# A change to a kernel

A Trainium2 kernel in raw Bass. Each change is traced through the code before it is run; then its result is given, and at the end why.

## The inputs

From the reference program:

~~~python
D_MODEL = 1024
BATCH = 1
SEQ = 256
DEPTH = 2
DEC_BATCH = 8
DEC_SEQ = 4
PAST_LEN = 1024
PAGE_SIZE = 128
N_MIXERS = 2
N_RET_LAYERS = (DEPTH + 1) // 2
N_MOBA_LAYERS = DEPTH // 2
RET_HEADS = 4
RET_DK = 256
RET_DV = 512
RET_CHUNK = 128
RET_QK = RET_HEADS * RET_DK
RET_V = RET_HEADS * RET_DV
MOBA_HEADS = 8
MOBA_DH = 128
MOBA_W = MOBA_HEADS * MOBA_DH
MOBA_BLOCK = 256
MOBA_TOPK = 3
MOBA_QBLK = 16
EPS = 1e-6
NEG = -1e30
kernel_name = "retnet_moba_hybrid_step"
_drawn_inputs = setup_inputs
def setup_inputs(seed: int = 0) -> dict:
    key = jax.random.key(seed)
    ks = jax.random.split(key, 20)
    n_pages = PAST_LEN // PAGE_SIZE
    used = DEC_BATCH * n_pages
    n_pool = used + max(1, used // 4)
    f32 = jnp.float32
    D = D_MODEL
    nrm = lambda k, shape, s: jax.random.normal(k, shape, f32) * s
    page_table = jax.random.permutation(ks[0], n_pool)[:used].reshape(DEC_BATCH, n_pages).astype(jnp.int32)
    return {
        "x_prompt": nrm(ks[1], (BATCH, SEQ, D), 1.0),
        "x_sample": nrm(ks[2], (DEC_BATCH, DEC_SEQ, D), 1.0),
        "c_prompt": nrm(ks[3], (BATCH, D), 1.0),
        "c_sample": nrm(ks[4], (DEC_BATCH, D), 1.0),
        "state_ret": nrm(ks[5], (N_RET_LAYERS, DEC_BATCH, RET_HEADS, RET_DK, RET_DV), 0.1),
        "cache_k": nrm(ks[6], (N_MOBA_LAYERS, n_pool, PAGE_SIZE, MOBA_HEADS, MOBA_DH), 1.0),
        "cache_v": nrm(ks[7], (N_MOBA_LAYERS, n_pool, PAGE_SIZE, MOBA_HEADS, MOBA_DH), 1.0),
        "page_table": page_table,
        "norm_g": 1.0 + nrm(ks[8], (DEPTH, D), 0.02),
        "w_ada": nrm(ks[9], (DEPTH, D, 3 * D), 0.5 * D ** -0.5),
        "b_ada": nrm(ks[10], (DEPTH, 3 * D), 0.02),
        "w_ret_in": nrm(ks[11], (N_RET_LAYERS, D, 2 * RET_QK + 2 * RET_V), D ** -0.5),
        "ret_gn_g": 1.0 + nrm(ks[12], (N_RET_LAYERS, RET_HEADS, RET_DV), 0.02),
        "w_ret_out": nrm(ks[13], (N_RET_LAYERS, RET_V, D), RET_V ** -0.5),
        "w_moba_in": nrm(ks[14], (N_MOBA_LAYERS, D, 4 * MOBA_W), D ** -0.5),
        "moba_q_g": 1.0 + nrm(ks[15], (N_MOBA_LAYERS, MOBA_DH), 0.02),
        "moba_k_g": 1.0 + nrm(ks[16], (N_MOBA_LAYERS, MOBA_DH), 0.02),
        "w_moba_out": nrm(ks[17], (N_MOBA_LAYERS, MOBA_W, D), MOBA_W ** -0.5),
    }
def setup_inputs(seed=0):
    import zlib
    import numpy as np
    out = dict(_drawn_inputs(seed))
    spreads = {}
    factors = {}
    for name, (base, spread) in spreads.items():
        noise = np.random.default_rng([zlib.crc32(name.encode()), seed]).standard_normal(out[name].shape)
        drawn = base * np.exp(spread * noise) if base else spread * noise
        out[name] = __import__('jax').numpy.asarray(drawn.astype(out[name].dtype))
    for name, factor in factors.items():
        out[name] = (out[name] * factor).astype(out[name].dtype)
    return out
~~~

## The kernel

This version passes the check below. Parts that the changes do not touch are left out, as marked.

~~~python
from contextlib import ExitStack
import numpy as np
import concourse.bass as bass
from concourse import mybir
F32 = mybir.dt.float32
F32R = mybir.dt.float32r
I32 = mybir.dt.int32
ALU = mybir.AluOpType
ACT = mybir.ActivationFunctionType
AX_X = mybir.AxisListType.X
P = 128
D = 1024
KT = D // P
CH = 512
NP = 256
NS = 8
TS = 4
ROWS = NP + NS * TS
RH, DK, DV = 4, 256, 512
MH, DH = 8, 128
PAGES = 8
PAST = PAGES * P
EPS = 1e-6
NEG = -1e30
RING = 4
ADA_FIRST, ADA_GATE = (2, 3, 0, 1), (4, 5)
RET_VT = RH * DV // P
CONSTS_FIRST = [("ident", P), ("rep", P), ("pick_prompt", P), ("pick_seq", P), ("eps", 1)]
CONSTS = CONSTS_FIRST + [
# ... lines 30 to 32 left out
def const_columns():
    at, out = 0, {}
    for name, n in CONSTS:
        out[name] = (at, n)
        at += n
    return out, at
# ... lines 39 to 42 left out
    def put(name, a):
        at, n = where[name]
        t[:, at:at + n] = np.asarray(a, np.float64).reshape(P, n)
# ... lines 46 to 80 left out
ADA_AT = {RH - 1: [(0, c) for c in ADA_GATE]}
G_AFTER = 3
SPLIT = [("ret", h, b) for h in range(RH) for b in range(3)] + [("moba", c, 0) for c in range(6)]
LOW_BY = {u: "vector" if u[0] == "ret" and u[2] else "gpsimd" for u in SPLIT}
LOW_LAG = 2
# ... lines 86 to 111 left out
    def use(label, bank):
        plan[label] = (bank, count[bank])
        count[bank] += 1
    def misc(label):
        use(label, 6 + turn["misc"] % 2)
        turn["misc"] += 1
    def pair(a, b):
        k = 2 * (turn["pair"] % 2)
        turn["pair"] += 1
        use(a, k)
        use(b, k + 1)
    def project(tag):
        use(("part",) + tag, 4)
        pair(("row",) + tag + (0,), ("row",) + tag + (1,))
        use(("row",) + tag + (2,), 5)
    def ada(layer, chunks):
        for c in chunks:
            use(("part", "ada", layer, c), 4)
            pair(("mod", layer, c, 0), ("mod", layer, c, 1))
    def turn_h(layer):
        for n in range(3):
            misc(("hT", layer, n, 0))
            misc(("hT", layer, n, 1))
# ... lines 135 to 138 left out
    def new(h, s):
        misc(("new", h, s, 0))
        misc(("new", h, s, 1))
# ... lines 142 to 173 left out
    def turn_rows(which):
        for n in range(2):
            misc(("pT", which, n, 0))
            misc(("pT", which, n, 1))
# ... lines 178 to 183 left out
    def prompt_values(h):
        use(("pP", h), 1)
        use(("pO", h), 2)
    def g_chunk(c, tiles):
        for n in tiles:
            if n == 0:
                use(("part", "moba", c), 4)
            use(("row", "moba", c, n), 3 * n)
            if n == 1:
                use(("row", "moba", c, 2), 5)
# ... lines 194 to 224 left out
def build(nc, t):
# ... lines 226 to 234 left out
    with ExitStack() as ctx:
        def sem(name):
            return ctx.enter_context(nc.semaphore(name))
        def sb(name, shape, dt=F32):
            return ctx.enter_context(nc.sbuf_tensor(name, shape, dt))
# ... lines 240 to 242 left out
        X = sb("x_rows", [P, 3, D])
# ... lines 244 to 263 left out
        def place(spec):
            at, out = 0, {}
            for name, shape in spec:
                n = int(np.prod(shape))
                v = arena[:, at:at + n]
                if len(shape) == 2:
                    v = v.rearrange("p (a b) -> p a b", a=shape[0])
                if len(shape) == 3:
                    v = v.rearrange("p (a b c) -> p a b c", a=shape[0], b=shape[1])
                out[name] = v
                at += n
            return out, at
        def rounded(name, shape, at):
            return nc.alloc_sbuf_tensor_at(name, [P] + list(shape), F32R, offset=at)
        def in_arena(spec, name):
            return arena_at + 4 * sum(int(np.prod(sh)) for _, sh in spec[:[x for x, _ in spec].index(name)])
        L0, _ = place(spec0)
        kM = rounded("keys_by_sequence", (NS, DK), in_arena(spec0, "kM"))
        kmix = rounded("key_parts", (DK,), in_arena(spec0, "kmix"))
        vmix = rounded("value_parts", (DV,), in_arena(spec0, "vmix"))
        h_high = rounded("h_high", (KT, ROWS), hT_at)
        w_low = rounded("weights_low", (RING, KT, CH), ring_at)
        w_high = [rounded("weights_high_0", (KT, CH), mod_at),
                  rounded("weights_high_1", (KT, CH), in_arena(spec1, "G") - 4 * 3 * D)]
        h_low = [rounded("h_low_0", (KT, NP), mod_at + 4 * 4 * D),
                 rounded("h_low_1", (KT, NP), in_arena(spec1, "G") + 4 * D)]
        L1, end1 = place(spec1)
        h_rows = arena[:, 0:3 * D].rearrange("p (a b) -> p a b", a=3)
        c_rows = L0["kM"].rearrange("p a b -> p (a b)")[:, 0:D]
        row_qk = L1["kt"].rearrange("p a b -> p (a b)")[:, 0:6 * D].rearrange(
            "p (w n c) -> p w n c", w=2, n=3)
        squares = arena[:, end1 - 9 * P:end1 - 9 * P + CH]
        gains = arena[:, end1 - 2 * DH:end1].rearrange("p (a b) -> p a b", a=2)
        GT = norm_b[:, 0:MH * 32].rearrange("p (a b) -> p a b", a=MH)
        oT = norm_b[:, 256:512].rearrange("p (a b) -> p a b", a=MH)
        py = [L1["py"], norm_b[:, 512:768].rearrange("p (a b) -> p a b", a=2)]
        kbT = norm_b[:, :].rearrange("p (a b) -> p a b", b=32)
        soft = cT[:, :, :].rearrange("p a b -> p (a b)")
        pqT = mod[:, 0, :, :].rearrange("p a b -> p (a b)").rearrange("p (h t) -> p h t", h=MH)
        pkT = mod[:, 1, :, :].rearrange("p a b -> p (a b)").rearrange("p (h t) -> p h t", h=MH)
        w_last = L1["kt"].rearrange("p a b -> p (a b)")[:, 0:KT * CH].rearrange(
            "p (k n) -> p k n", k=KT)
        pyT = pqT
        bank = [ctx.enter_context(nc.psum_tensor(f"bank{b}", [P, CH], F32)) for b in range(8)]
        def const(name, pattern=None, **kw):
            at, n = cols[name]
            v = consts[:, at:at + n]
            return v.rearrange(pattern, **kw) if pattern else v
        ident = const("ident")
        SUMSQ, ROOT, RSTD, MEANVAR, SD, RSD = 0, 3, 6, 10, 16, 19
        MS, MSD, RMS4, BN = 24, 28, 32, 36
        PNEG, PSUM, PRS = 42, 44, 46
        DEN, RDEN, PICK, LOW, TOPT, TIE = 48, 49, 50, 52, 53, 54
        PEN, BMAX, MAXB, BIAS, SUMS, DENS = 58, 62, 66, 68, 74, 80
        def st(at, n=1):
            return stat[:, at:at + n]
        landed = [sem(f"landed{i}") for i in range(RING)]
        full = [sem(f"bank_full{b}") for b in range(8)]
        free = [sem(f"bank_read{b}") for b in range(8)]
        half_used = sem("half_used")
        consts_in, x_in, c_in, gn_in, gains_in, pages_in = (
            sem(n) for n in ("consts_in", "x_in", "c_in", "gn_in", "gains_in", "pages_in"))
        bias_in, tables_in = sem("bias_in"), sem("tables_in")
        norm_in = [sem(f"norm_in{i}") for i in range(2)]
        k_parts, v_parts = sem("k_parts"), sem("v_parts")
        psum_zeroed, pool_zeroed, c_silu = sem("psum_zeroed"), sem("pool_zeroed"), sem("c_silu")
        sumsq, root, dve_step, h_ready = sem("sumsq"), sem("root"), sem("dve_step"), sem("h_ready")
        kM_ready, gate_ready, sT_ready = (sem(n) for n in ("kM_ready", "gate_ready", "sT_ready"))
        state_new = sem("state_new")
        state_out = [sem(f"state_out{i}") for i in range(2 * RH)]
        var_ready, sd_ready, y_ready, x_done = (sem(n) for n in ("var_ready", "sd_ready", "y_ready", "x_done"))
        sq_ready, ms_ready, msd_ready, qk_rows = (sem(n) for n in ("sq_ready", "ms_ready", "msd_ready", "qk_rows"))
        yTs_ready = sem("yTs_ready")
        h_high_ready, high_ready, high_used = sem("h_high_ready"), sem("high_ready"), sem("high_used")
        low_ready = {e: sem("low_ready_" + e) for e in ("vector", "gpsimd")}
        h_joined = sem("h_joined")
        w_last_in, y_out = sem("w_last_in"), sem("y_out")
        v_half_used = sem("v_half_used")
        qb_ready, qd_ready, kt_ready, new_k_ready = (
            sem(n) for n in ("qb_ready", "qd_ready", "kt_ready", "new_k_ready"))
        bias_ready, P_ready, px_ready, pP_ready, pr_ready, py_ready = (
            sem(n) for n in ("bias_ready", "P_ready", "px_ready", "pP_ready", "pr_ready", "py_ready"))
        prompt_state_out, k_out, rows_out = sem("prompt_state_out"), sem("k_out"), sem("rows_out")
        def wait_full(eng, label):
            b, n = plan[label]
            eng.wait_ge(full[b], n + 1)
            return bank[b]
        def wait_read(eng, label):
            b, n = plan[label]
            eng.wait_ge(free[b], n + 1)
        def wait_unit(eng, u):
            n = unit_at[u]
            eng.wait_ge(landed[n % RING], landed_at[n])
            return ring[:, n % RING, :]
        def sealed(ins, label):
            ins.then_inc(full[plan[label][0]], 1)
        def read_out(ins, label):
            ins.then_inc(free[plan[label][0]], 1)
        def state_slot(h, s):
            return ring[:, unit_at[("state", h, s // 4)] % RING, :].rearrange(
                "p (s k v) -> p s k v", s=4, k=2)[:, s % 4, :, :]
        def split_at(u):
            n = SPLIT.index(u)
            return n, sum(LOW_BY[x] == LOW_BY[u] for x in SPLIT[:n])
        def low_weights(eng, tensor_tensor, u):
            n, m = split_at(u)
            tag = u if u[0] == "ret" else u[:2]
            high = w_high[u[0] == "moba"]
            wait_full(eng, ("part",) + tag)
            slot = unit_at[u] % RING
            for k in range(KT):
                eng.wait_ge(high_ready, 4 * n + k // 2 + 1)
                tensor_tensor(w_low[:, slot, k, :], ring[:, slot, k * CH:(k + 1) * CH], high[:, k, :].bitcast(F32),
                              ALU.subtract).then_inc(low_ready[LOW_BY[u]], 1)
        block = ctx.enter_context(nc.Block())
        @block.sync
        def _(sp):
            def released(n):
                kind, a, b = units[n]
                if kind == "ada":
                    wait_full(sp, ("part", "ada", a, b))
                elif kind == "ret":
                    wait_full(sp, ("row", "ret", a, b, 1))
                elif kind == "rout" and b == 0:
                    sp.wait_ge(half_used, a + 1)
                elif kind in ("rout", "moba"):
                    wait_full(sp, ("row", kind, a, 1))
                elif kind == "state":
                    for s in range(4 * b, 4 * b + 4):
                        sp.wait_ge(state_new, NS * a + s + 1)
                        sp.dma_start(t["state_sample"][0, s, a].rearrange("(k p) v -> p k v", p=P),
                                     state_slot(a, s)).then_inc(state_out[2 * a + b], 16)
                    sp.wait_ge(state_out[2 * a + b], 64)
                elif kind == "k":
                    sp.wait_ge(kt_ready, 8 * a + 4 * b + 4)
                elif kind == "v" and b == 0:
                    sp.wait_ge(v_half_used, a + 1)
                elif kind == "v":
                    wait_full(sp, ("PV", a))
            xs = t["x_sample"].rearrange("b s d -> (b s) d")
            first = sum(n for _, n in CONSTS_FIRST)
            sp.dma_start(consts[:, 0:first], t["consts"][:, 0:first]).then_inc(consts_in, 16)
            page = {}
            for n, (kind, a, b) in enumerate(units):
                if n == 1:
                    sp.wait_ge(pool_zeroed, 2)
                    sp.dma_start(c_rows[0:1, :], t["c_prompt"]).then_inc(c_in, 16)
                    sp.dma_start(c_rows[1:1 + NS, :], t["c_sample"]).then_inc(c_in, 16)
                    sp.dma_start(bias_ada[0:12, :], t["b_ada"].rearrange("l (c n) -> (l c) n", c=6)).then_inc(bias_in, 16)
                    sp.dma_start(norm_b[:, :], t["norm_g"][0:1, :].partition_broadcast(P)).then_inc(norm_in[0], 16)
                if n == len(ADA_FIRST):
                    sp.dma_start(consts[:, first:], t["consts"][:, first:]).then_inc(tables_in, 16)
                if n == 3:
                    sp.dma_start(X[:, 0:2, :], t["x_prompt"][0].rearrange("(n p) d -> p n d", p=P)).then_inc(x_in, 16)
                    for i in range(4):
                        sp.dma_start(X[32 * i:32 * i + 32, 2, :], xs).then_inc(x_in, 16)
                if n >= RING:
                    released(n - RING)
                slot, got = ring[:, n % RING, :], landed[n % RING]
                w = slot.rearrange("p (k n) -> p k n", k=KT)
                if kind == "ada":
                    src = t["w_ada"][a].rearrange("(k p) n -> p k n", p=P)
                    sp.dma_start(w, src[:, :, b * CH:(b + 1) * CH]).then_inc(got, 16)
                elif kind == "ret":
                    src = t["w_ret_in"][0].rearrange("(k p) n -> p k n", p=P)
                    if b == 0:
                        sp.dma_start(w[:, :, 0:DK], src[:, :, a * DK:(a + 1) * DK]).then_inc(got, 16)
                        at = RH * DK + a * DK
                        sp.dma_start(w[:, :, DK:2 * DK], src[:, :, at:at + DK]).then_inc(got, 16)
                    else:
                        at = 2 * RH * DK + (b - 1) * RH * DV + a * DV
                        sp.dma_start(w, src[:, :, at:at + DV]).then_inc(got, 16)
                elif kind == "state":
                    for s in range(4 * b, 4 * b + 4):
                        sp.dma_start(state_slot(a, s), t["state_ret"][0, s, a].rearrange("(k p) v -> p k v", p=P)
                                     ).then_inc(got, 16)
                elif kind == "rout":
                    src = t["w_ret_out"][0, b * D:(b + 1) * D].rearrange("(k p) n -> p k n", p=P)
                    sp.dma_start(w, src[:, :, a * CH:(a + 1) * CH]).then_inc(got, 16)
                elif kind in ("moba", "mout"):
                    src = t["w_moba_in" if kind == "moba" else "w_moba_out"][0].rearrange("(k p) n -> p k n", p=P)
                    sp.dma_start(w, src[:, :, a * CH:(a + 1) * CH]).then_inc(got, 16)
                elif kind == "k":
                    if a == 0 and b == 0:
                        sp.dma_start(ptab[:, :], t["page_table"].rearrange("(o b) n -> o (b n)", o=1)
                                     ).then_inc(pages_in, 16)
                        sp.wait_ge(pages_in, 16)
                    if b == 0:
                        page[a] = [sp.value_load(ptab[0:1, PAGES * a + j:PAGES * a + j + 1], min_val=0,
                                                 max_val=t["cache_k"].shape[1] - 1) for j in range(PAGES)]
                    for j in range(4):
                        src = t["cache_k"][0, bass.ds(page[a][4 * b + j], 1)].rearrange("o p h d -> (o p) (h d)")
                        sp.dma_start(slot[:, j * D:(j + 1) * D], src).then_inc(got, 16)
                elif kind == "v":
                    for j in range(4):
                        src = t["cache_v"][0, bass.ds(page[a][4 * b + j], 1)].rearrange(
                            "o (i p) h d -> (o p) i (h d)", p=32)
                        sp.dma_start(slot[32 * j:32 * j + 32, :].rearrange("p (i n) -> p i n", i=4),
                                     src).then_inc(got, 16)
            wait_full(sp, ("QK", NS - 1))
            sp.dma_start(w_last, t["w_moba_out"][0].rearrange("(k p) n -> p k n", p=P)[:, :, CH:2 * CH]
                         ).then_inc(w_last_in, 16)
            yp = t["y_prompt"][0].rearrange("(n p) d -> n p d", p=P)
            ys = t["y_sample"].rearrange("b s d -> (b s) d")
            for n in range(3):
                sp.wait_ge(x_done, 3 + n + 1)
                sp.dma_start(yp[n] if n < 2 else ys, X[:, n, :] if n < 2 else X[0:32, 2, :]).then_inc(y_out, 16)
            sp.wait_ge(y_out, 48)
        @block.tensor
        def _(pe):
            opened = [0] * 8
            def open_bank(label):
                b, n = plan[label]
                assert opened[b] == n, label
                opened[b] += 1
                if n:
                    pe.wait_ge(free[b], n)
                return bank[b]
            def add_groups(tag):
                label = ("row",) + tag + (2,)
                o = open_bank(label)
                wait_read(pe, ("part",) + tag)
                sealed(pe.matmul(o[:, :], const("rep"), part[:, :], start=True, stop=True), label)
            def project(tag, xT, tiles, between=None, before_half=None):
                outs, halves = {}, len(tiles)
                for half in range(halves):
                    if half and before_half:
                        before_half()
                    w = wait_unit(pe, tiles[half]).rearrange("p (k n) -> p k n", k=KT)
                    ends = half == halves - 1
                    for n in (2, 0, 1):
                        label = ("part",) + tag if n == 2 else ("row",) + tag + (n,)
                        if half == 0:
                            outs[n] = open_bank(label)
                        o = outs[n]
                        for k in range(KT):
                            kk = half * KT + k
                            if n == 2:
                                g = 32 * (k % 4)
                                last = pe.matmul(o[g:g + 32, :], xT[:, kk, NP:ROWS], w[:, k, :],
                                                 start=kk < 4, stop=ends and k >= 4)
                            else:
                                if between and half == 0:
                                    between(KT * n + k)
                                last = pe.matmul(o[:, :], xT[:, kk, n * P:(n + 1) * P], w[:, k, :],
                                                 start=kk == 0, stop=ends and k == KT - 1)
                        if ends:
                            sealed(last, label)
                        elif n == 1:
                            last.then_inc(half_used, 1)
                add_groups(tag)
            def project_parts(tag, unit, between=None):
                n, m = split_at(unit)
                layer = int(unit[0] == "moba")
                xs = [[part_[:, :, i * P:(i + 1) * P] for i in range(2)] for part_ in (h_high, h_low[layer])]
                high, low = w_high[layer], w_low[:, unit_at[unit] % RING]
                w = wait_unit(pe, unit).rearrange("p (k n) -> p k n", k=KT)
# ... lines 521 to 564 left out
            def turn(label, srcs):
                o = open_bank(label)
                for i, src in enumerate(srcs):
                    last = pe.transpose(o[:, i * P:(i + 1) * P], src, ident)
                sealed(last, label)
            def turn_h(layer):
                for n in range(3):
                    pe.wait_ge(h_ready, 3 * layer + n + 1)
                    for half in range(2):
                        turn(("hT", layer, n, half),
                             [h_rows[:, n, (4 * half + k) * P:(4 * half + k + 1) * P] for k in range(4)])
                for n in range(3):
                    for half in range(2):
                        wait_read(pe, ("hT", layer, n, half))
            def turn_y(h):
                for n in range(3):
                    pe.wait_ge(y_ready, 3 * h + n + 1)
                    turn(("yT", h, n), [L0["y"][:, n, k * P:(k + 1) * P] for k in range(4)])
# ... lines 583 to 593 left out
            def new(h, s, j):
                if s == 0 and j == 0:
                    pe.wait_ge(kM_ready, h + 1)
                    pe.wait_ge(v_parts, 2 * h + 2)
                o = open_bank(("new", h, s, j))
                sealed(pe.matmul(o[:, :], kM[:, s, j * P:(j + 1) * P], vmix[:, :], start=True, stop=True),
                       ("new", h, s, j))
            def new_of_head_before(k):
                if k < NS:
                    for j in range(2):
                        new(h - 1, k, j)
            for h in range(RH):
# ... lines 606 to 632 left out
                for s in range(NS):
                    wait_unit(pe, ("state", h, s // 4))
                    old = state_slot(h, s)
                    for j in range(2):
                        n = 2 * s + j
# ... lines 638 to 654 left out
            def last_head_turned():
                turn_y(RH - 1)
                for n in range(3):
                    wait_read(pe, ("yT", RH - 1, n))
# ... lines 659 to 665 left out
            def turn_rows(k):
                which = c - 4
                i = k - (3, 5)[which]
                if 0 <= i < 4:
                    pe.wait_ge(qk_rows, 6 * (which + 1))
                    turn(("pT", which, i // 2, i % 2),
                         [row_qk[:, which, i // 2, (4 * (i % 2) + j) * P:(4 * (i % 2) + j + 1) * P] for j in range(4)])
# ... lines 673 to 683 left out
            def sample_scores(s):
                o = open_bank(("QK", s))
                pe.wait_ge(new_k_ready, 1)
                pe.wait_ge(kt_ready, 8 * s + 8)
                pe.wait_ge(qd_ready, s + 1)
                qs = L1["qd"][:, s % 2, :].rearrange("p (g j e m) -> p g j e m", g=4, j=4, e=2)
                for e in range(2):
                    for j in range(4):
                        for g in range(4):
                            last = pe.matmul(o[32 * g:32 * g + 32, 0:288], qs[:, g, j, e, :], kt[:, 2 * g + e, j, :],
                                             start=e == 0 and j == 0, stop=e == 1 and j == 3)
                sealed(last, ("QK", s))
# ... lines 696 to 718 left out
            def prompt_scores(h):
                o = open_bank(("pS", h))
                pe.matmul(o[:, 0:P], pqT[:, h, 0:P], pkT[:, h, 0:P], start=True, stop=True, skip_group_check=True)
                sealed(pe.matmul(o[:, P:3 * P], pqT[:, h, P:NP], pkT[:, h, :], start=True, stop=True,
                                 skip_group_check=True), ("pS", h))
            def prompt_values(h):
                pe.wait_ge(pP_ready, h + 1)
                turn(("pP", h), [L1["px"][:, j * P:(j + 1) * P] for j in range(3)])
                o = open_bank(("pO", h))
                wait_read(pe, ("pP", h))
                vh = [L1["v"][:, n, h * DH:(h + 1) * DH] for n in range(2)]
                pe.matmul(o[:, 0:DH], L1["pPT"][:, 0, :], vh[0], start=True, stop=True, skip_group_check=True)
                pe.matmul(o[:, DH:2 * DH], L1["pPT"][:, 1, :], vh[0], start=True, stop=False, skip_group_check=True)
                sealed(pe.matmul(o[:, DH:2 * DH], L1["pPT"][:, 2, :], vh[1], start=False, stop=True,
                                 skip_group_check=True), ("pO", h))
            def weights(tag):
                if tag == ("mout", 1):
                    pe.wait_ge(w_last_in, 16)
                    return w_last
                return wait_unit(pe, tag + (0,)).rearrange("p (k n) -> p k n", k=KT)
            def prompt_tile(tag, xT, n):
                w = weights(tag)
                o = open_bank(("row",) + tag + (n,))
                for k in range(KT):
                    last = pe.matmul(o[:, :], xT[:, k, n * P:(n + 1) * P], w[:, k, :], start=k == 0, stop=k == KT - 1)
                sealed(last, ("row",) + tag + (n,))
            def sample_tile(tag):
                w = weights(tag)
                o = open_bank(("part",) + tag)
                for k in range(KT):
                    g = 32 * (k % 4)
                    last = pe.matmul(o[g:g + 32, :], hT[:, k, NP:ROWS], w[:, k, :], start=k < 4, stop=k >= 4)
                sealed(last, ("part",) + tag)
            def head_turned(h):
                pe.wait_ge(py_ready, 2 * h + 2)
                turn(("pY", h), [py[h % 2][:, n, :] for n in range(2)])
            def sequence_turned(s):
                wait_read(pe, ("PV", s))
                turn(("OT", s), [L1["oc"]])
            def g_chunk(c, tiles):
                for n in tiles:
                    if n == 0:
                        sample_tile(("moba", c))
                    pe.wait_ge(h_joined, n + 1)
                    prompt_tile(("moba", c), hT, n)
                    if n == 1:
                        add_groups(("moba", c))
            prompt_scores(0)
            g_chunk(6, (0,))
            prompt_values(0)
            for s in range(NS):
                if s + 1 < MH:
                    prompt_scores(s + 1)
                if s == NS - 1:
                    for h in (s - 1, s):
                        head_turned(h)
                    for h in (s - 1, s):
                        wait_read(pe, ("pY", h))
                sample_scores(s)
                if s == NS - 1:
                    prompt_tile(("mout", 0), pyT, 0)
                if s == 0:
                    g_chunk(6, (1,))
                if s:
                    sequence_turned(s - 1)
                if s + 1 < MH:
                    prompt_values(s + 1)
                if 0 < s < NS - 1:
                    head_turned(s - 1)
                sample_values(s)
                if s == G_AFTER:
                    g_chunk(7, range(2))
                    for half in range(2):
                        wait_read(pe, ("row", "moba", 6 + half, 2))
                        turn(("GT", half), [L1["G"][:, 2, (4 * half + j) * P:(4 * half + j + 1) * P]
                                            for j in range(4)])
            prompt_tile(("mout", 0), pyT, 1)
            sequence_turned(NS - 1)
            prompt_tile(("mout", 1), pyT, 0)
            pe.wait_ge(yTs_ready, 1)
            sample_tile(("mout", 0))
            prompt_tile(("mout", 1), pyT, 1)
            add_groups(("mout", 0))
            sample_tile(("mout", 1))
            add_groups(("mout", 1))
        @block.scalar
        def _(act):
            readers = []
            def copy_part(tag):
                o = wait_full(act, ("part",) + tag)
                if readers:
                    wait_full(act, readers[-1])
                read_out(nc.scalar.activation(part[:, :], o[:, :], ACT.Copy), ("part",) + tag)
                readers.append(("mod", tag[1], tag[2], 1) if tag[0] == "ada" else ("row",) + tag + (2,))
            def norm_rows(layer):
                for n in range(3):
                    if layer:
                        act.wait_ge(x_done, n + 1)
                    elif n == 0:
                        act.wait_ge(x_in, 80)
                    nc.scalar.activation(h_rows[:, n, :], X[:, n, :], ACT.Square,
                                         accum_out=st(SUMSQ + n)).then_inc(sumsq, 1)
                act.wait_ge(sumsq, 3 * layer + 3)
                nc.scalar.activation(st(ROOT, 3), st(SUMSQ, 3), ACT.Sqrt, bias=const("eps"),
                                     scale=1.0 / D).then_inc(root, 1)
            def turned(dst, label, n):
                o = wait_full(act, label)
                m = P if n < 2 else 32
                read_out(nc.scalar.activation(dst[:, :, n * P:n * P + m],
                                              o[:, :].rearrange("p (k m) -> p k m", k=4)[:, :, 0:m], ACT.Copy), label)
            def high_weights(u, pairs):
                n, _ = split_at(u)
                w = wait_unit(act, u)
                for i in pairs:
                    if n:
                        if i < 3:
                            act.wait_ge(high_used, 3 * (n - 1) + i + 1)
                        else:
                            p = SPLIT[n - 1]
                            wait_full(act, ("row",) + (p if p[0] == "ret" else p[:2]) + (1,))
                    nc.scalar.activation(w_high[u[0] == "moba"][:, 2 * i:2 * i + 2, :].rearrange("p a b -> p (a b)"),
                                         w[:, 2 * i * CH:(2 * i + 2) * CH], ACT.Copy).then_inc(high_ready, 1)
            def turn_h(layer):
                for n in range(3):
                    for half in range(2):
                        if n == 2:
                            turned(hT[:, 4 * half:4 * half + 4, :], ("hT", layer, n, half), n)
                            continue
                        o = wait_full(act, ("hT", layer, n, half))
                        nc.scalar.activation(h_high[:, 4 * half:4 * half + 4, n * P:(n + 1) * P],
                                             o[:, :].rearrange("p (k m) -> p k m", k=4),
                                             ACT.Copy).then_inc(h_high_ready, 1)
            act.wait_ge(consts_in, 16)
            act.wait_ge(c_in, 32)
            nc.scalar.activation(c_rows, c_rows, ACT.Silu).then_inc(c_silu, 1)
            for c in ADA_FIRST:
                copy_part(("ada", 0, c))
                if c == ADA_FIRST[2]:
                    norm_rows(0)
            turn_h(0)
            act.wait_ge(h_ready, 3)
            high_weights(("ret", 0, 0), range(4))
            act.wait_ge(tables_in, 16)
            q, k, kd = L0["q"], L0["k"], L0["kd"]
            for h in range(RH):
                high_weights(("ret", h, 1), range(2))
                copy_part(("ret", h, 0))
                high_weights(("ret", h, 1), range(2, 4))
                if h:
                    wait_full(act, ("S2", h - 1, 1))
                    act.wait_ge(kM_ready, h)
                for n in range(3):
                    label = ("row", "ret", h, 0, n)
                    o = wait_full(act, label)
                    nc.scalar.activation(q[:, n, :], o[:, 0:DK], ACT.Copy,
                                         scale=const("qdec_p" if n < 2 else "qdec_s")[:, h:h + 1])
                    if n < 2:
                        nc.scalar.activation(kd[:, n, :], o[:, DK:2 * DK], ACT.Copy,
                                             scale=const("kdec_p")[:, h:h + 1])
                    else:
                        nc.scalar.activation(L0["kx"], o[:, DK:2 * DK], ACT.Copy, scale=const("kdec_s")[:, h:h + 1])
                        nc.scalar.activation(kmix[:, :], o[:, DK:2 * DK], ACT.Copy, scale=const("kdec_s")[:, h:h + 1])
                    read_out(nc.scalar.activation(k[:, n, :], o[:, DK:2 * DK], ACT.Copy, scale=DK ** -0.5), label)
                high_weights(("ret", h, 2), range(2))
                copy_part(("ret", h, 1))
                high_weights(("ret", h, 2), range(2, 4))
                if h:
                    for n in range(3):
                        turned(L0["yT"][:, 4 * h - 4:4 * h, :], ("yT", h - 1, n), n)
                copy_part(("ret", h, 2))
                for n in range(3):
                    label = ("row", "ret", h, 2, n)
                    o = wait_full(act, label)
                    if h:
                        act.wait_ge(y_ready, 3 * (h - 1) + n + 1)
                    read_out(nc.scalar.activation(L0["G"][:, n, :], o[:, :], ACT.Silu), label)
                for layer, c in ADA_AT.get(h, ()):
                    copy_part(("ada", layer, c))
                if h:
                    act.wait_ge(prompt_state_out, 16 * h)
                for j in range(2):
                    o = wait_full(act, ("S1", h, j))
                    read_out(nc.scalar.activation(L0["S1"][:, j, :], o[:, :], ACT.Copy), ("S1", h, j))
                copy_part(("o", h))
                for n in range(3):
                    act.wait_ge(var_ready, 3 * h + n + 1)
                    nc.scalar.activation(st(SD + n), st(MEANVAR + 2 * n + 1), ACT.Sqrt,
                                         bias=const("eps")).then_inc(sd_ready, 1)
                    if h + 1 < RH:
                        high_weights(("ret", h + 1, 0), (n,) if n < 2 else (2, 3))
            for n in range(3):
                turned(L0["yT"][:, 4 * RH - 4:4 * RH, :], ("yT", RH - 1, n), n)
            copy_part(("rout", 0))
            for c in ADA_FIRST[:3]:
                copy_part(("ada", 1, c))
            copy_part(("rout", 1))
            norm_rows(1)
            copy_part(("ada", 1, ADA_FIRST[3]))
            copy_part(("ada", 1, ADA_GATE[0]))
            act.wait_ge(prompt_state_out, 16 * RH)
            high_weights(("moba", 0, 0), range(2))
            copy_part(("ada", 1, ADA_GATE[1]))
            turn_h(1)
            high_weights(("moba", 0, 0), range(2, 4))
            for c in range(6):
                def turned_rows():
                    for n in range(2):
                        for half in range(2):
                            dst = (pqT, pkT)[c - 4]
                            turned(dst[:, 4 * half:4 * half + 4, :], ("pT", c - 4, n, half), n)
                if c < 4:
                    high_weights(("moba", c + 1, 0), range(2))
                copy_part(("moba", c))
                if c == 4:
                    turned_rows()
                    high_weights(("moba", c + 1, 0), range(2))
                if c < 5:
                    high_weights(("moba", c + 1, 0), range(2, 4))
                for n in range(3):
                    label = ("row", "moba", c, n)
                    done = 3 * c + n
                    if c < 4:
                        o = wait_full(act, label)
                        if done:
                            act.wait_ge(ms_ready, done)
                        nc.scalar.activation(squares, o[:, :], ACT.Square).then_inc(sq_ready, 1)
                        act.wait_ge(ms_ready, done + 1)
                        nc.scalar.activation(st(MSD, 4), st(MS, 4), ACT.Sqrt, bias=const("eps"),
                                             scale=1.0 / DH).then_inc(msd_ready, 1)
                if c == 5:
                    turned_rows()
                if c == 4:
                    act.wait_ge(qk_rows, 12)
                    kp = t["k_prompt"][0, 0].rearrange("(n p) h d -> n p (h d)", p=P)
                    for n in range(2):
                        act.dma_start(kp[n], row_qk[:, 1, n, :]).then_inc(k_out, 16)
                    act.dma_start(t["k_sample"][0].rearrange("b s h d -> (b s) (h d)"), row_qk[0:32, 1, 2, :]
                                  ).then_inc(k_out, 16)
            px, x = L1["px"], L1["x"]
            def prompt_exps(h):
                act.wait_ge(px_ready, h + 1)
                nc.scalar.activation(px[:, 0:P], px[:, 0:P], ACT.Exp, bias=st(PNEG), accum_out=st(PSUM))
                nc.scalar.activation(px[:, P:3 * P], px[:, P:3 * P], ACT.Exp, bias=st(PNEG + 1),
                                     accum_out=st(PSUM + 1)).then_inc(pP_ready, 1)
            def prompt_turned(h):
                o = wait_full(act, ("pP", h))
                if h:
                    wait_full(act, ("pO", h - 1))
                read_out(nc.scalar.activation(L1["pPT"].rearrange("p a b -> p (a b)"), o[:, 0:3 * P], ACT.Copy),
                         ("pP", h))
            def prompt_rows(h):
                act.wait_ge(pr_ready, h + 1)
                o = wait_full(act, ("pO", h))
                if h >= 2:
                    wait_full(act, ("pY", h - 2))
                nc.scalar.activation(py[h % 2][:, 0, :], o[:, 0:DH], ACT.Copy, scale=st(PRS))
                read_out(nc.scalar.activation(py[h % 2][:, 1, :], o[:, DH:2 * DH], ACT.Copy, scale=st(PRS + 1)),
                         ("pO", h))
            def gate_values(c, tiles):
                act.wait_ge(h_joined, 2)
                for n in tiles:
                    if n == 0:
                        copy_part(("moba", c))
                    label = ("row", "moba", c, n)
                    o = wait_full(act, label)
                    read_out(nc.scalar.activation(L1["G"][:, n, (c - 6) * CH:(c - 5) * CH], o[:, :], ACT.Silu), label)
            def head_turned(h):
                o = wait_full(act, ("pY", h))
                read_out(nc.scalar.activation(pyT[:, h, :], o[:, 0:NP], ACT.Copy), ("pY", h))
            def sequence_turned(s):
                o = wait_full(act, ("OT", s))
                read_out(nc.scalar.activation(
                    oT[:, :, TS * s:TS * s + TS].rearrange("p (g e) q -> p g e q", g=4),
                    o[:, 0:P].rearrange("p (g m) -> p g m", g=4)[:, :, 0:8].rearrange("p g (e q) -> p g e q", e=2),
                    ACT.Copy), ("OT", s))
            act.wait_ge(new_k_ready, 1)
            prompt_exps(0)
            gate_values(6, (0,))
            prompt_turned(0)
            prompt_rows(0)
            for s in range(NS):
                if s + 1 < MH:
                    prompt_exps(s + 1)
                if s == NS - 1:
                    head_turned(s - 1)
                    head_turned(s)
                if s:
                    sequence_turned(s - 1)
                if s + 1 < MH:
                    prompt_turned(s + 1)
                if 0 < s < NS - 1:
                    head_turned(s - 1)
                act.wait_ge(bias_ready, s + 1)
                for b in range(5):
                    m = slice(64 * b, min(64 * b + 64, 288))
                    last = nc.scalar.activation(x[:, m], x[:, m], ACT.Exp, bias=st(BIAS + b),
                                                accum_out=st(SUMS + b))
                last.then_inc(P_ready, 1)
                o = wait_full(act, ("PT", s))
                if s:
                    wait_read(act, ("PV", s - 1))
                nc.scalar.activation(L1["PTs"][:, 0:2, :].rearrange("p a b -> p (a b)"), o[:, 0:2 * P], ACT.Copy)
                nc.scalar.activation(st(DENS, 5), o[:, 3 * P:3 * P + 5], ACT.Copy, accum_out=st(DEN))
                read_out(nc.scalar.activation(L1["PTs"][0:32, 2, :], o[0:32, 2 * P:3 * P], ACT.Copy), ("PT", s))
                if s == 0:
                    gate_values(6, (1, 2))
                if s + 1 < MH:
                    prompt_rows(s + 1)
                if s == G_AFTER:
                    gate_values(7, range(3))
                    for half in range(2):
                        label = ("GT", half)
                        o = wait_full(act, label)
                        read_out(nc.scalar.activation(GT[:, 4 * half:4 * half + 4, :],
                                                      o[:, :].rearrange("p (k m) -> p k m", k=4)[:, :, 0:32],
                                                      ACT.Copy), label)
            sequence_turned(NS - 1)
            copy_part(("mout", 0))
            copy_part(("mout", 1))
        @block.gpsimd
        def _(pool):
# ... lines 1040 to 1064 left out
                def gate_rows(n):
                    wait_read(pool, ("row", "o", h, n))
                    pool.wait_ge(gate_ready, 3 * h + n + 1)
                    nc.gpsimd.tensor_tensor(y[:, n, :], y[:, n, :], G[:, n, :], ALU.mult).then_inc(y_ready, 1)
# ... lines 1069 to 1098 left out
            def pad_queries(s):
                if s >= 2:
                    wait_full(pool, ("QK", s - 2))
                    pool.wait_ge(py_ready, 2 * (s - 1))
                for i in range(4):
                    for e in range(2):
                        dst = L1["qd"][32 * i:32 * i + 32, s % 2, :].rearrange(
                            "p (g j e m) -> p g j e m", g=4, j=4, e=2)
                        at = 8 * i + TS * e
                        last = nc.gpsimd.tensor_copy(dst[:, :, :, e, at:at + TS],
                                                     qb[32 * i:32 * i + 32, :, e, :, TS * s:TS * s + TS])
                last.then_inc(qd_ready, 1)
# ... lines 1111 to 1141 left out
            for i in range(2 * RH):
                pool.wait_ge(state_out[i], 64)
        @block.vector
        def _(dve):
            steps = [0]
            def link(ins):
                steps[0] += 1
                ins.then_inc(dve_step, 1)
                dve.wait_ge(dve_step, steps[0])
# ... lines 1151 to 1153 left out
            def h_scaled(layer):
                dve.wait_ge(root, layer + 1)
                link(nc.vector.reciprocal(st(RSTD, 3), st(ROOT, 3)))
                for n in range(3):
                    last = nc.vector.scalar_tensor_tensor(h_rows[:, n, :], X[:, n, :], st(RSTD + n),
                                                          mod[:, 0, n // 2, :], ALU.mult, ALU.mult)
                link(last)
            def h_shifted(layer):
                for n in range(3):
                    nc.vector.tensor_tensor(h_rows[:, n, :], h_rows[:, n, :], mod[:, 1, n // 2, :],
                                            ALU.add).then_inc(h_ready, 1)
# ... lines 1165 to 1178 left out
            def turn_h(layer):
                for n in range(2):
                    for half in range(2):
                        label = ("hT", layer, n, half)
                        o = wait_full(dve, label)
                        dve.wait_ge(h_high_ready, 4 * layer + 2 * n + half + 1)
                        ks = slice(4 * half, 4 * half + 4)
                        read_out(nc.vector.tensor_tensor(h_low[layer][:, ks, n * P:(n + 1) * P],
                                                         o[:, :].rearrange("p (k m) -> p k m", k=4),
                                                         h_high[:, ks, n * P:(n + 1) * P].bitcast(F32),
                                                         ALU.subtract), label)
            def add_to_x(tag, c, tiles=range(3)):
                cs = slice(c * CH, (c + 1) * CH)
                for n in tiles:
                    label = ("row",) + tag + (n,)
                    o = wait_full(dve, label)
                    tmp = h_rows[:, n, cs]
                    read_out(nc.vector.tensor_tensor(tmp, o[:, :], mod[:, 2, n // 2, cs], ALU.mult), label)
                    wait_read(dve, label)
                    ins = nc.vector.tensor_tensor(X[:, n, cs], X[:, n, cs], tmp, ALU.add)
                    if c == 1:
                        ins.then_inc(x_done, 1)
# ... lines 1201 to 1214 left out
            def states(h, sequences):
                for s in sequences:
                    for j in range(2):
                        label = ("new", h, s, j)
                        o = wait_full(dve, label)
                        sv = state_slot(h, s)[:, j, :]
                        read_out(nc.vector.scalar_tensor_tensor(sv, sv, (1.0 - 2.0 ** (-5.0 - h)) ** TS, o[:, :],
                                                                ALU.mult, ALU.add), label)
                    wait_read(dve, ("new", h, s, 1))
                    dve.sem_inc(state_new, 1)
            for h in range(RH):
                gamma = 1.0 - 2.0 ** (-5.0 - h)
# ... lines 1227 to 1262 left out
                def layer_norm(n):
                    label = ("row", "o", h, n)
                    o = wait_full(dve, label)
                    link(nc.vector.bn_stats(st(BN, 6), o[:, :]))
                    nc.vector.bn_aggr(st(MEANVAR + 2 * n, 2), st(BN, 6)).then_inc(var_ready, 1)
                    dve.wait_ge(sd_ready, 3 * h + n + 1)
                    link(nc.vector.reciprocal(st(RSD + n), st(SD + n)))
                    if h:
                        wait_full(dve, ("yT", h - 1, n))
                    read_out(nc.vector.tensor_scalar(L0["y"][:, n, :], o[:, :], st(MEANVAR + 2 * n), st(RSD + n),
                                                     ALU.subtract, ALU.mult), label)
                for n in range(3):
                    layer_norm(n)
                for j in range(2):
                    label = ("S2", h, j)
                    o = wait_full(dve, label)
                    S = L0["S1"][:, j, :]
# ... lines 1280 to 1315 left out
            def prompt_max(h):
                o = wait_full(dve, ("pS", h))
                if h:
                    wait_full(dve, ("pP", h - 1))
                read_out(nc.vector.scalar_tensor_tensor(px, const("dist_p"), -(2.0 ** (-8.0 * (h + 1) / MH)),
                                                        o[:, 0:3 * P], ALU.mult, ALU.add), ("pS", h))
                wait_read(dve, ("pS", h))
                nc.vector.tensor_reduce(st(PNEG), px[:, 0:P], AX_X, ALU.max, negate=True)
                nc.vector.tensor_reduce(st(PNEG + 1), px[:, P:3 * P], AX_X, ALU.max, negate=True).then_inc(px_ready, 1)
            def prompt_sums(h):
                dve.wait_ge(pP_ready, h + 1)
                if h:
                    wait_read(dve, ("pO", h - 1))
                nc.vector.reciprocal(st(PRS, 2), st(PSUM, 2)).then_inc(pr_ready, 1)
# ... lines 1330 to 1336 left out
            def output_rows(s):
                o = wait_full(dve, ("PV", s))
                wait_read(dve, ("PT", s))
                link(nc.vector.reciprocal(st(RDEN), st(DEN)))
                link(nc.vector.tensor_scalar(st(PICK, 2), const("hmask"), st(RDEN), None, ALU.mult))
                if s:
                    wait_full(dve, ("OT", s - 1))
                link(nc.vector.tensor_scalar(L1["oc"], o[:, 0:DH], st(PICK), None, ALU.mult))
                read_out(nc.vector.scalar_tensor_tensor(L1["oc"], o[:, DH:2 * DH], st(PICK + 1), L1["oc"],
                                                        ALU.mult, ALU.add), ("PV", s))
# ... lines 1347 to 1403 left out
_INS = ["x_prompt", "x_sample", "c_prompt", "c_sample", "state_ret", "cache_k", "cache_v", "page_table", "norm_g",
        "w_ada", "b_ada", "w_ret_in", "ret_gn_g", "w_ret_out", "w_moba_in", "moba_q_g", "moba_k_g", "w_moba_out"]
_OUTS = [("y_prompt", (1, NP, D)), ("y_sample", (NS, TS, D)), ("state_prompt", (1, 1, RH, DK, DV)),
         ("state_sample", (1, NS, RH, DK, DV)), ("k_prompt", (1, 1, NP, MH, DH)), ("v_prompt", (1, 1, NP, MH, DH)),
         ("k_sample", (1, NS, TS, MH, DH)), ("v_sample", (1, NS, TS, MH, DH))]
def kernel(**inputs):
# ... lines 1410 to 1413 left out
    for name in _INS + ["consts"]:
        a = const_table() if name == "consts" else np.ascontiguousarray(inputs[name])
        arrays[f"in_{name}"] = a
        t[name] = nc.dram_tensor(f"in_{name}", a.shape, mybir.dt.from_np(a.dtype), kind="ExternalInput").ap()
    for name, shape in _OUTS:
        t[name] = nc.dram_tensor(f"out_{name}", shape, F32, kind="ExternalOutput").ap()
# ... lines 1420 to 1423 left out
~~~

## The check

Each version is built for the chip and then run in the instruction-level simulator with its race detector on. The run must end, and the outputs must be finite and agree with the reference within bounds. A version can fail by a data race, a semaphore race, a deadlock, NaN or inf, wrong values, a read of memory that it has not written, or a refusal by the build. The simulator fills memory that was never written with NaN and refuses most reads of bytes that still belong to an earlier tile.

## Change 1, to the kernel above

~~~diff
--- before.py
+++ after.py
@@ -389,10 +389,6 @@
                 elif kind in ("rout", "moba"):
                     wait_full(sp, ("row", kind, a, 1))
                 elif kind == "state":
-                    for s in range(4 * b, 4 * b + 4):
-                        sp.wait_ge(state_new, NS * a + s + 1)
-                        sp.dma_start(t["state_sample"][0, s, a].rearrange("(k p) v -> p k v", p=P),
-                                     state_slot(a, s)).then_inc(state_out[2 * a + b], 16)
                     sp.wait_ge(state_out[2 * a + b], 64)
                 elif kind == "k":
                     sp.wait_ge(kt_ready, 8 * a + 4 * b + 4)
@@ -848,6 +844,11 @@
                         nc.scalar.activation(h_high[:, 4 * half:4 * half + 4, n * P:(n + 1) * P],
                                              o[:, :].rearrange("p (k m) -> p k m", k=4),
                                              ACT.Copy).then_inc(h_high_ready, 1)
+            def store_states(h):
+                for s in range(NS):
+                    act.wait_ge(state_new, NS * h + s + 1)
+                    act.dma_start(t["state_sample"][0, s, h].rearrange("(k p) v -> p k v", p=P),
+                                  state_slot(h, s)).then_inc(state_out[2 * h + s // 4], 16)
             act.wait_ge(consts_in, 16)
             act.wait_ge(c_in, 32)
             nc.scalar.activation(c_rows, c_rows, ACT.Silu).then_inc(c_silu, 1)
@@ -881,6 +882,8 @@
                     read_out(nc.scalar.activation(k[:, n, :], o[:, DK:2 * DK], ACT.Copy, scale=DK ** -0.5), label)
                 high_weights(("ret", h, 2), range(2))
                 copy_part(("ret", h, 1))
+                if h:
+                    store_states(h - 1)
                 high_weights(("ret", h, 2), range(2, 4))
                 if h:
                     for n in range(3):
@@ -909,6 +912,7 @@
             for n in range(3):
                 turned(L0["yT"][:, 4 * RH - 4:4 * RH, :], ("yT", RH - 1, n), n)
             copy_part(("rout", 0))
+            store_states(RH - 1)
             for c in ADA_FIRST[:3]:
                 copy_part(("ada", 1, c))
             copy_part(("rout", 1))
~~~

### Trace

1. Hunks in order.
 - Hunk 1: `released` on SP keeps only `sp.wait_ge(state_out[2 * a + b], 64)` for a state unit. The waits on `state_new` and the four stores leave SP.
 - Hunk 2: new `store_states(h)` on the scalar queue: eight waits on `state_new`, eight DMAs from `state_slot(h, s)` to `state_sample`, each adding 16 to `state_out[2*h + s//4]`.
 - Hunk 3: `store_states(h - 1)` inside head h, after `copy_part(("ret", h, 1))`, between the two halves of `high_weights(("ret", h, 2), ...)`.
 - Hunk 4: `store_states(RH - 1)` after `copy_part(("rout", 0))`.

2. Counts. For h=0: s=0..3 wait for 1..4 and add 4*16=64 to `state_out[0]`; s=4..7 wait for 5..8 and add 64 to `state_out[1]`. For h=3: s=7 waits for 8*3+7+1=32, and `state_out[7]` reaches 64. Every semaphore reaches exactly the 64 that SP and the pool tail `pool.wait_ge(state_out[i], 64)` ask for. Only full totals are waited on, so no partial DMA increment can satisfy a wait.

3. Does each store read finished data? DVE does `wait_read(dve, ("new", h, s, 1))` before `dve.sem_inc(state_new, 1)`. The two halves retire through their `free` banks; j=0 is ahead on the in-order vector queue. The act wait on `state_new` is the same one SP used. The destination slices are disjoint over (s, h). An ACT-issued plain copy from SBUF to DRAM is HWDGE and legal. No race here.

4. Is the slot held until the store has landed? SP refills it only after `released(n - RING)`, which still waits for 64 on the completion semaphore. That closes overwriting, but it also makes SP's progress depend on the scalar queue reaching `store_states`. In the old code SP issued those stores itself.

5. Question: what must the scalar queue pass before `store_states(h - 1)`? For h=1, in order: `high_weights(("ret", 1, 1), ...)`, `copy_part(("ret", 1, 0))`, the q/k copies, then `high_weights(("ret", 1, 2), range(2))`. The latter begins with `w = wait_unit(act, u)`, that is `landed[n % RING]` for unit ("ret", 1, 2). So act needs that weight load landed before any store of head 0 is issued.

6. What must SP pass to load ("ret", 1, 2)? `stream_units` is left out, so its index is not printed. The consumption order is: PE walks `wait_unit(pe, ("state", h, s // 4))` in head h, and the next head's three projections follow. With the stream in that order, let ("state", 0, 0) be unit m. Then ("state", 0, 1) is m+1, ("ret", 1, 0) m+2, ("ret", 1, 1) m+3 and ("ret", 1, 2) m+4. With `RING = 4`, loading m+4 first runs `released(m)`: `sp.wait_ge(state_out[0], 64)`.

7. The increments of `state_out[0]` now come only from `store_states(0)`. Act sits at `wait_unit` for m+4, SP sits before the DMA for m+4, and neither can go first. In the old code SP waited on `state_new`, supplied by PE and DVE, and stored itself, so act's wait was eventually met. An extra unit between would only raise the distance above 4, with the same cycle. A stream that loads ("ret", 1, 0) ahead of the head-0 states would avoid it; that runs against the consumption order.

8. Middle and last trips. h=2 and h=3 have the same shape with `state_out[2]` and `state_out[4]`, but h=1 already stops. The tail: after ("state", 3, 0) and ("state", 3, 1), the two `rout` units of c=0 are +2 and +3. `copy_part(("rout", 0))` needs only those, so `store_states(3)` at that point precedes the +4 wait. This placement is coherent. It also agrees with the stream order assumed in step 6, since the store there comes before any wait on a unit at distance 4.

9. Would the second half of `high_weights` add another cycle? If PE's `new(h - 1, ...)` matmuls were in the ("ret", h, 2) projection, pairs 2 and 3 would be withheld as well; that call site is left out. The cycle in step 7 does not need it.

10. Weighing: counts, data order and legality hold. The certain fault under the natural stream order is SP waiting for `state_out[0]` while act waits for the weights that SP has not loaded. It is met in head 1 on every schedule, with no race before it. The residual doubt is the unprinted unit order. The forecast is a deadlock.

Verdict before the run: it deadlocks (chance of passing: 10 in 100).

### Result

The version deadlocked.

~~~text
DeadlockException: Deadlock detected!
simulate(): machine quiescent with 19 timeline(s) still parked — deadlock:
  core 0 I-100: parked on SemWait { wait: SyncWait { sync_type: semaphore, id: 144, ant_name: Some("state_out0"), wait_mode: sem_ge_imm, wait_value: Some(64), wait_reg: None }, receive_overhead_ns: 0 }
  core 0 I-1792: parked on SemWait { wait: SyncWait { sync_type: semaphore, id: 116, ant_name: Some("bank_read4"), wait_mode: sem_ge_imm, wait_value: Some(10), wait_reg: None }, receive_overhead_ns: 29 }
  core 0 I-4634: parked on SemWait { wait: SyncWait { sync_type: semaphore, id: 103, ant_name: Some("landed3"), wait_mode: sem_ge_imm, wait_value: Some(96), wait_reg: None }, receive_overhead_ns: 4 }
  core 0 I-5427: parked on SemWait { wait: SyncWait { sync_type: semaphore, id: 131, ant_name: Some("k_parts"), wait_mode: sem_ge_imm, wait_value: Some(2), wait_reg: None }, receive_overhead_ns: 35 }
  core 0 I-6030: parked on SemWait { wait: SyncWait { sync_type: semaphore, id: 109, ant_name: Some("bank_full5"), wait_mode: sem_ge_imm, wait_value: Some(6), wait_reg: None }, receive_overhead_ns: 7 }
[cut]
~~~

## Trying a fix

Steps 5 to 7 found it. SP is parked on `state_out0` at 64. The wait for `landed3` at 96 is likely the scalar queue's for ("ret", 1, 2), whose load SP withholds. The half-unit stores must precede their dependants. The message is cut.

~~~diff
--- before.py
+++ after.py
@@ -845,6 +845,6 @@
                                              o[:, :].rearrange("p (k m) -> p k m", k=4),
                                              ACT.Copy).then_inc(h_high_ready, 1)
-            def store_states(h):
-                for s in range(NS):
+            def store_states(h, b):
+                for s in range(4 * b, 4 * b + 4):
                     act.wait_ge(state_new, NS * h + s + 1)
                     act.dma_start(t["state_sample"][0, s, h].rearrange("(k p) v -> p k v", p=P),
@@ -881,8 +881,8 @@
                         nc.scalar.activation(kmix[:, :], o[:, DK:2 * DK], ACT.Copy, scale=const("kdec_s")[:, h:h + 1])
                     read_out(nc.scalar.activation(k[:, n, :], o[:, DK:2 * DK], ACT.Copy, scale=DK ** -0.5), label)
+                if h:
+                    store_states(h - 1, 0)
                 high_weights(("ret", h, 2), range(2))
                 copy_part(("ret", h, 1))
-                if h:
-                    store_states(h - 1)
                 high_weights(("ret", h, 2), range(2, 4))
                 if h:
@@ -896,4 +896,6 @@
                         act.wait_ge(y_ready, 3 * (h - 1) + n + 1)
                     read_out(nc.scalar.activation(L0["G"][:, n, :], o[:, :], ACT.Silu), label)
+                if h:
+                    store_states(h - 1, 1)
                 for layer, c in ADA_AT.get(h, ()):
                     copy_part(("ada", layer, c))
@@ -913,6 +915,7 @@
                 turned(L0["yT"][:, 4 * RH - 4:4 * RH, :], ("yT", RH - 1, n), n)
             copy_part(("rout", 0))
-            store_states(RH - 1)
-            for c in ADA_FIRST[:3]:
+            for i, c in enumerate(ADA_FIRST[:3]):
+                if i < 2:
+                    store_states(RH - 1, i)
                 copy_part(("ada", 1, c))
             copy_part(("rout", 1))
~~~

Each half is stored before the scalar queue needs a unit whose load awaits it. SP formerly waited for the same `state_new` counts before those loads, so they should be reachable at the new places. Every `state_out` semaphore still gets four increments of 16, and the slots stay held until 64. The remaining risk is the unprinted unit order around the ada and `rout` units, where another cycle could hide; the likely order admits none. Chance of passing: 88 in 100.

The patched version passed the check.

The run confirms that no queue is parked with these placements; on a chip the patched version was not run. It cures the fault and keeps all `state_sample` stores on the scalar queue. It gives up one block of eight stores per head for two of four. The forecast guessed at the left-out unit order around the ada and `rout` units. The tail split was not tested alone, so that it was needed is not proven.

## Why change 1 failed

The rule is that a queue may not wait for a load which itself waits for work that this queue has yet to issue. It comes from the code's own waits: `wait_unit` on the scalar queue, and `released` ahead of each refill of a ring slot on SP. Before the change SP issued the stores inside `released` itself, so they did not need the scalar queue to get past its wait for the weights. A chip would hang as well (not run), since these are the program's own semaphore waits.

The trace in hindsight. The forecast was right, and steps 5 to 7 decided it. Steps 6 and 7 rested on the unprinted `stream_units`; the sum 16 + 64 + 16 = 96 on `landed3`, for units 3, 7 and 11, fits the assumed distance of four. Step 8's tail distances rest on the same order; the deadlock in head 1 never reaches them, and the patched version splits the tail stores, so its run does not test that placement. Step 9 left open a second cycle through PE's `new` matmuls. In the patched version the first four `state_new` counts of head h - 1 are awaited before any part of `high_weights(("ret", h, 2), ...)` and the last four after all of it, and the run shows no such cycle.

To carry over. When stores that free a ring slot move to another queue, list every load that queue waits for before issuing them; none may be a load that itself waits for those stores, here any load one `RING` or more later in the stream.
